# A change to a kernel

A Trainium2 kernel in Tile. Each change is traced through the code before it is run; then its result is given, and at the end why.

## The inputs

From the reference program:

~~~python
D_MODEL = 1024
BATCH = 1
SEQ = 512
DEPTH = 1
HEAD_DIM = 64
N_DIFF_HEADS = D_MODEL // 256
DIFF_WIDTH = N_DIFF_HEADS * 2 * HEAD_DIM
N_NAT_HEADS = D_MODEL // 128
NAT_WIDTH = N_NAT_HEADS * HEAD_DIM
MIX_WIDTH = DIFF_WIDTH + NAT_WIDTH
GRID_W = 64
NAT_KH_MAX = 8
NAT_KW = 16
Q_BLOCK = 128
N_EXPERTS = 32
TOP_K = 4
D_FF_EXPERT = D_MODEL
SWIGLU_LIMIT = 7.0
SWIGLU_ALPHA = 1.702
MOE_BLOCK = 128
RMS_EPS = 1e-6
kernel_name = "hybrid_diffattn_natten_moe_encoder"
_drawn_inputs = setup_inputs
def setup_inputs(seed: int = 0) -> dict:
    key = jax.random.key(seed)
    ks = jax.random.split(key, 24)
    f32 = jnp.float32
    D, F = D_MODEL, D_FF_EXPERT
    n = lambda k, shape, s: jax.random.normal(k, shape, f32) * s
    return {
        "x": n(ks[0], (BATCH, SEQ, D), 1.0),
        "c": n(ks[1], (BATCH, D), 1.0),
        "w_ada": n(ks[2], (DEPTH, D, 6 * D), 0.5 * D ** -0.5),
        "b_ada": n(ks[3], (DEPTH, 6 * D), 0.02),
        "g_pre_mix": 1.0 + n(ks[4], (DEPTH, D), 0.02),
        "g_post_mix": 1.0 + n(ks[5], (DEPTH, D), 0.02),
        "w_in": n(ks[6], (DEPTH, D, 3 * MIX_WIDTH), D ** -0.5),
        "w_out": n(ks[7], (DEPTH, MIX_WIDTH, D), MIX_WIDTH ** -0.5),
        "lam_q1": n(ks[8], (DEPTH, HEAD_DIM), 0.1),
        "lam_k1": n(ks[9], (DEPTH, HEAD_DIM), 0.1),
        "lam_q2": n(ks[10], (DEPTH, HEAD_DIM), 0.1),
        "lam_k2": n(ks[11], (DEPTH, HEAD_DIM), 0.1),
        "g_subln": 1.0 + n(ks[12], (DEPTH, 2 * HEAD_DIM), 0.02),
        "nat_rpb": n(ks[13], (DEPTH, N_NAT_HEADS, 2 * NAT_KH_MAX - 1, 2 * NAT_KW - 1), 0.02),
        "g_pre_ffn": 1.0 + n(ks[14], (DEPTH, D), 0.02),
        "g_post_ffn": 1.0 + n(ks[15], (DEPTH, D), 0.02),
        "w_router": n(ks[16], (DEPTH, D, N_EXPERTS), D ** -0.5),
        "b_router": n(ks[17], (DEPTH, N_EXPERTS), 0.01),
        "w1": n(ks[18], (DEPTH, N_EXPERTS, D, 2 * F), D ** -0.5),
        "b1": n(ks[19], (DEPTH, N_EXPERTS, 2 * F), 0.01),
        "w2": n(ks[20], (DEPTH, N_EXPERTS, F, D), F ** -0.5),
        "b2": n(ks[21], (DEPTH, N_EXPERTS, D), 0.01),
    }
def setup_inputs(seed=0):
    import zlib
    import numpy as np
    out = dict(_drawn_inputs(seed))
    spreads = {}
    factors = {'g_pre_mix': 4.667,
     'g_post_mix': 4.234,
     'lam_k1': 6.26,
     'lam_q2': 6.278,
     'g_subln': 3.871,
     'nat_rpb': 8.0,
     'g_post_ffn': 8.0,
     'b_router': 3.171,
     'b1': 8.0,
     'b2': 8.0}
    for name, (base, spread) in spreads.items():
        noise = np.random.default_rng([zlib.crc32(name.encode()), seed]).standard_normal(out[name].shape)
        drawn = base * np.exp(spread * noise) if base else spread * noise
        out[name] = __import__('jax').numpy.asarray(drawn.astype(out[name].dtype))
    for name, factor in factors.items():
        out[name] = (out[name] * factor).astype(out[name].dtype)
    return out
~~~

## The kernel

This version passes the check below. Parts that the changes do not touch are left out, as marked.

~~~python
from contextlib import ExitStack
import concourse.bass as bass
import concourse.tile as tile
from concourse import mybir
from concourse._compat import with_exitstack
from concourse.masks import make_identity
F32 = mybir.dt.float32
F32R = mybir.dt.float32r
BF16 = mybir.dt.bfloat16
I32 = mybir.dt.int32
U32 = mybir.dt.uint32
AF = mybir.ActivationFunctionType
ALU = mybir.AluOpType
AX = mybir.AxisListType
PSUM = bass.MemoryType.PSUM
DRAM = bass.MemoryType.DRAM
P = 128
D = 1024
L = 512
KT = D // P
NT = L // P
NE = 32
TOPK = 4
EPS = 1e-6
NEG = -1.0e30
LAM_INIT = 0.2
MAXOVER = 16
RING_A = 4
RING_B = 4
NDYN = 2
@with_exitstack
def encoder_layer(ctx: ExitStack, tc: tile.TileContext, x, c, w_ada, b_ada, g_pre_mix, g_post_mix,
# ... lines 33 to 35 left out
    ENG = mybir.EngineType
    xr = x[0].rearrange("(r i c) d -> i r c d", r=8, i=4)
    outr = out[0].rearrange("(r i c) d -> i r c d", r=8, i=4)
    cp = ctx.enter_context(tc.tile_pool(name="cp", bufs=1))
    rawa = ctx.enter_context(tc.tile_pool(name="rawa", bufs=RING_A))
    drp = ctx.enter_context(tc.tile_pool(name="drp", bufs=1, space=DRAM))
    def split(hi, lo, src):
        nc.scalar.activation(hi, src, AF.Copy)
        nc.vector.tensor_tensor(out=lo, in0=src, in1=hi.bitcast(F32), op=ALU.subtract)
    def rsqrt(v, y, h, q):
        nc.vector.tensor_scalar(y.bitcast(I32), v.bitcast(I32), -0.5, 1597463007.0, ALU.mult, ALU.add)
        nc.vector.tensor_scalar(h, v, -0.5, None, ALU.mult)
        yield 1
        for i in range(3):
            nc.vector.tensor_mul(q, y, y)
            nc.vector.tensor_mul(q, q, h)
            nc.vector.scalar_tensor_tensor(out=v if i == 2 else y, in0=q, scalar=1.5, in1=y, op0=ALU.add, op1=ALU.mult)
            yield 1
    def rstd(pool, ss):
        n = ss.shape[-1]
        nc.vector.tensor_scalar(ss, ss, 1.0 / D, EPS, ALU.mult, ALU.add)
        w = pool.tile([P, 3, n], F32, name="rq")
        for _ in rsqrt(ss, w[:, 0, :], w[:, 1, :], w[:, 2, :]):
            pass
# ... lines 60 to 62 left out
    class Feed:
        def __init__(self):
            self.items, self.ready, self.n = [], [], 0
        def add(self, name, *srcs, ring=0):
            self.items.append((name, srcs, ring))
        def load(self):
# ... lines 69 to 72 left out
            w = rings[ring].tile([P, 2048], F32, tag="raw%d" % ring, name="raw")
# ... lines 74 to 87 left out
        def take(self, name):
            got, w = self.ready.pop(0)
            assert got == name, (got, name)
            return w
    feed = Feed()
    def add_ada(n):
        for h in range(2):
            feed.add("ada%d" % n, adaw[:, h * 4:h * 4 + 4, n * 512:(n + 1) * 512])
    def add_in(kind, g):
        col = (1536 if g >= 2 else 0) + (g % 2) * 256 + {"q": 0, "k": 512, "v": 1024}[kind]
        feed.add("%s%d" % (kind, g), winv[:, :, col:col + 256])
# ... lines 99 to 111 left out
    ident = cp.tile([P, P], F32, name="ident")
    make_identity(nc, ident)
    mod_d = drp.tile([4, 4 * D], F32, name="mod_d")
    x1 = cp.tile([P, NT, D], F32, name="x1")
    mixT = x1.rearrange("p t (k q) -> p k t q", k=KT)
    with ExitStack() as m:
        k1 = m.enter_context(tc.tile_pool(name="k1", bufs=1))
        k2 = m.enter_context(tc.tile_pool(name="k2", bufs=2))
        k3 = m.enter_context(tc.tile_pool(name="k3", bufs=3))
        pp = m.enter_context(tc.tile_pool(name="pp", bufs=2, space=PSUM))
        m.enter_context(tc.manual_schedule(engines={ENG.PE, ENG.SP}))
        st = m.enter_context(tc.tile_pool(name="st", bufs=1))
        rows = st.tile([4 * KT, P], F32, name="rows")
        for t in range(NT):
            nc.sync.dma_start(x1[:, t, :], xr[t])
            if t == 0:
                for n, src in enumerate((c[0], b_ada[0, D:2 * D], b_ada[0, 0:D], g_pre_mix[0])):
# ... lines 129 to 131 left out
        hTh = k1.tile([P, KT, L], F32R, name="hTh")
        hTl = k1.tile([P, KT, L], F32R, name="hTl")
        cz = k1.tile([P, KT, 32], F32, name="cz")
        def ada_chunk(n, tag):
            ps = pp.tile([P, 512], F32, tag=tag, name="adaps")
            for hk in range(2):
                wv = feed.take("ada%d" % n).rearrange("p (k n) -> p k n", k=4)
                for k in range(4):
                    nc.tensor.matmul(ps[k * 32:k * 32 + 32, :], cz[:, hk * 4 + k, :], wv[:, k, :],
                                     start=(hk == 0), stop=(hk == 1), skip_group_check=True)
                feed.load()
            part = k2.tile([P, 512], F32, name="part", bufs=1)
            nc.scalar.activation(part, ps, AF.Copy)
            return part
        if True:
            cps = pp.tile([P, 4, KT], F32, tag="O", name="cps")
            nc.tensor.transpose(cps.rearrange("p a k -> p (a k)"), rows, ident[:4 * KT, :4 * KT])
            cols = st.tile([P, 4, KT], F32, name="cols")
            nc.vector.tensor_copy(cols, cps)
            sg = st.tile([P, KT], F32, name="sg")
# ... lines 152 to 155 left out
            ss = st.tile([P, 2, NT], F32, name="ss")
            rs = st.tile([P, NT], F32, name="rs")
            for i in range(NT):
                for j in range(2):
                    jk = k2.tile([P, L], F32, tag="s0", name="jk", bufs=3)
# ... lines 161 to 163 left out
            def xturn(i):
                xt = x1[:, i, :]
                nc.vector.tensor_scalar_mul(xt, xt, rs[:, i:i + 1])
                for q in range(2):
                    tp = pp.tile([P, 4, P], F32, tag="T", name="tp")
                    for j in range(4):
                        k = 4 * q + j
                        nc.tensor.transpose(tp[:, j, :], xt[:, k * P:(k + 1) * P], ident)
                    nc.scalar.activation(xnT[:, 4 * q:4 * q + 4, i, :], tp, AF.Copy)
            ones = st.tile([P, 1], F32, name="ones")
            nc.gpsimd.memset(ones, 1.0)
            gs = st.tile([P, KT], F32, name="gs")
            sh = st.tile([P, KT], F32, name="sh")
            def modcol(n, hs, dst):
                part = ada_chunk(n, "mm")
                mcol = pp.tile([P, 4], F32, tag="O", name="mcol")
                for j in range(4):
                    nc.tensor.matmul(mcol[:, j:j + 1], part[:, j * P:(j + 1) * P], ones, start=True, stop=True)
                nc.vector.tensor_tensor(out=dst[:, hs], in0=mcol, in1=cols[:, 1 if dst is gs else 2, hs], op=ALU.add)
                if dst is gs:
                    nc.vector.scalar_tensor_tensor(out=gs[:, hs], in0=gs[:, hs], scalar=1.0, in1=cols[:, 3, hs],
                                                   op0=ALU.add, op1=ALU.mult)
            for hf in range(2):
                hs = slice(hf * 4, hf * 4 + 4)
                modcol(2 + hf, hs, gs)
                if hf == 0:
# ... lines 190 to 199 left out
        pi = k1.tile([P, 1], I32, name="pi")
        ci = k1.tile([P, 1], I32, name="ci")
        pf = k1.tile([P, 1], F32, name="pf")
        cf = k1.tile([P, 1], F32, name="cf")
        nc.gpsimd.iota(pi, pattern=[[0, 1]], base=0, channel_multiplier=1)
        nc.vector.tensor_scalar(ci, pi, 15, None, ALU.bitwise_and)
        nc.vector.tensor_copy(pf, pi)
        nc.vector.tensor_copy(cf, ci)
        posq = k1.tile([P, 1], F32, name="posq")
        nc.vector.tensor_scalar_mul(pf, pf, 4.0)
        nc.vector.scalar_tensor_tensor(out=posq, in0=cf, scalar=-3.0, in1=pf, op0=ALU.mult, op1=ALU.add)
        dist = k1.tile([P, 7 * P], F32, name="dist")
        nc.gpsimd.iota(dist.rearrange("p (a r c) -> p a r c", a=7, r=8), pattern=[[-16, 7], [-64, 8], [-1, 16]], base=48,
                       channel_multiplier=0, allow_small_or_imprecise_dtypes=True)
        nc.vector.tensor_scalar(dist, dist, posq, None, ALU.add)
        nc.vector.scalar_tensor_tensor(out=dist, in0=dist, scalar=-1.0, in1=dist, op0=ALU.mult, op1=ALU.max)
        mask = k1.tile([P, 7 * P], F32, name="mask")
        mlo = k1.tile([P, 3], F32, name="mlo")
        nc.vector.tensor_scalar(mlo[:, 0:1], cf, 8.0, None, ALU.add)
        nc.vector.tensor_scalar(mlo[:, 1:2], cf, -8.0, 0.0, ALU.add, ALU.max)
        nc.vector.tensor_scalar(mlo[:, 2:3], cf, 8.0, 8.0, ALU.min, ALU.add)
        wnd = k2.tile([P, 7 * P], F32, tag="tab", name="wnd", bufs=3)
        MOFF = (0, 3 * P, 5 * P)
        for n, nb in ((0, 3), (1, 2), (2, 2)):
            sl = slice(MOFF[n], MOFF[n] + nb * P)
            nc.gpsimd.iota(wnd[:, sl].rearrange("p (a r c) -> p a r c", a=nb, r=8), pattern=[[16, nb], [0, 8], [1, 16]],
                           base=0, channel_multiplier=0, allow_small_or_imprecise_dtypes=True)
            nc.vector.tensor_scalar(wnd[:, sl], wnd[:, sl], mlo[:, n:n + 1], None, ALU.subtract)
            nc.vector.tensor_scalar(mask[:, sl], wnd[:, sl], 0.0, NEG, ALU.is_lt, ALU.mult)
            nc.vector.tensor_scalar(wnd[:, sl], wnd[:, sl], 16.0, NEG, ALU.is_ge, ALU.mult)
            nc.vector.tensor_add(mask[:, sl], mask[:, sl], wnd[:, sl])
        lv = k2.tile([P, 4, 64], F32, tag="s0", name="lv", bufs=3)
        for n, a in enumerate((lam_q1, lam_k1, lam_q2, lam_k2)):
            nc.gpsimd.dma_start(lv[:, n, :], bass.AP(a.tensor, a.offset, [[0, P], [1, 64]]))
        le = k1.tile([P, 2], F32, name="le")
        lj = k1.tile([P, 64], F32, name="lj")
# ... lines 236 to 238 left out
        en = k1.tile([P, 2], F32, name="en")
        ei = k1.tile([P, 2], I32, name="ei")
        er = k1.tile([P, 2], F32, name="er")
        nc.vector.tensor_scalar(en, le, 1.4426950408889634, 127.0, ALU.mult, ALU.min)
        nc.vector.tensor_scalar(ei, en, -126.0, None, ALU.max)
        nc.vector.tensor_copy(en, ei)
        nc.vector.scalar_tensor_tensor(out=er, in0=en, scalar=-0.693359375, in1=le, op0=ALU.mult, op1=ALU.add)
        nc.vector.scalar_tensor_tensor(out=er, in0=en, scalar=2.12194440e-4, in1=er, op0=ALU.mult, op1=ALU.add)
        nc.vector.tensor_scalar(er, er, -1.0, 1.0, ALU.max, ALU.min)
        nc.vector.tensor_scalar_mul(le, er, 1.0 / 40320)
        for cf_ in (1.0 / 5040, 1.0 / 720, 1.0 / 120, 1.0 / 24, 1.0 / 6, 0.5, 1.0):
# ... lines 250 to 253 left out
        lam2 = k1.tile([P, 2], F32, name="lam2")
# ... lines 255 to 257 left out
        onesr = k1.tile([P, P], F32R, name="onesr")
        nc.gpsimd.memset(onesr.bitcast(F32), 1.0 / P)
        gsub = k1.tile([P, 1], F32, name="gsub")
        nc.gpsimd.dma_start(gsub, g_subln[0].rearrange("(p o) -> p o", o=1))
        nc.vector.tensor_scalar_mul(gsub, gsub, 1.0 - LAM_INIT)
        RW = 1536
        rpb_d = drp.tile([8, 16, 64], F32, name="rpb_d")
        rpb_q = drp.tile([8, P * RW], F32, name="rpb_q")
        rz = k1.tile([P, 64], F32, name="rz")
        def rpb_rows():
            nc.gpsimd.memset(rz, 0.0)
            for h in range(8):
                nc.gpsimd.dma_start(rz[h * 16:h * 16 + 15, 16:47], nat_rpb[0, h])
            nc.gpsimd.dma_start(rpb_d.rearrange("h r u -> (h r) u"), rz)
        def rpb_skew(h):
            nc.sync.dma_start(bass.AP(rpb_q.tensor, rpb_q.offset + h * P * RW, [[16 * RW + 64, 8], [RW + 1, 16], [1, 1024]]),
                                bass.AP(rpb_d.tensor, rpb_d.offset + h * 1024, [[0, 8], [0, 16], [1, 1024]]))
        def win(name):
            w = feed.take(name)
            wh = k2.tile([P, KT, 256], F32R, tag="wh", name="wh")
            wl = k2.tile([P, KT, 256], F32R, tag="wl", name="wl")
            wv = w.rearrange("p (k n) -> p k n", k=KT)
            for hs in (slice(0, 4), slice(4, 8)):
                split(wh[:, hs, :], wl[:, hs, :], wv[:, hs, :])
            feed.load()
            return wh, wl
        def three(ps, ah, al, bh, bl, k, n):
            nc.tensor.matmul(ps, ah, bh, start=(k == 0), stop=False)
            nc.tensor.matmul(ps, al, bh, start=False, stop=False)
            nc.tensor.matmul(ps, ah, bl, start=False, stop=(k == n - 1))
        vals, qks = {}, {}
        def subln(h):
            def tmp(tag, bufs):
                return k2.tile([P, NT, P], F32, tag=tag, name="sub", bufs=bufs)
# ... lines 292 to 294 left out
            sqh = k2.tile([P, NT, P], F32R, tag="sqh", name="sqh", bufs=1)
            sql = k2.tile([P, NT, P], F32R, tag="sql", name="sql", bufs=1)
# ... lines 297 to 299 left out
            ps = pp.tile([P, NT, P], F32, tag="T", name="ps")
            nc.tensor.matmul(ps, onesr, sqh, start=True, stop=False)
            nc.tensor.matmul(ps, onesr, sql, start=False, stop=True)
            nc.vector.tensor_scalar(v, ps, EPS, None, ALU.add)
            y, hh, q = tmp("sy", 1), tmp("sqh", 1), tmp("sql", 1)
# ... lines 305 to 309 left out
        def stream():
            def half(ps, w, mt, kk):
                cs = slice(mt * P, (mt + 1) * P)
                for k in range(4 * kk, 4 * kk + 4):
                    three(ps, w[0][:, k, cs], w[1][:, k, cs], hTh[:, k, :], hTl[:, k, :], k, KT)
            def ada(n):
                part = ada_chunk(n, "mm")
                nc.gpsimd.dma_start(mod_d[:, (n - 4) * 512:(n - 3) * 512],
                                    part.rearrange("(q r) n -> q r n", q=4)[:, 0, :])
            wv = win("v0")
            wq = win("q0")
            for g in range(4):
                vh = k2.tile([P, NT, 256], F32R, name="vh")
                vl = k2.tile([P, NT, 256], F32R, name="vl")
                for t in range(NT):
                    ps = pp.tile([P, 512], F32, tag="mm", name="ps")
                    ts = slice(t * P, (t + 1) * P)
                    for k in range(KT):
                        three(ps[:, :256], hTh[:, k, ts], hTl[:, k, ts], wv[0][:, k, :], wv[1][:, k, :], k, KT)
                    split(vh[:, t, :], vl[:, t, :], ps[:, :256])
                    yield False
                vals[g] = (vh, vl)
                wk = win("k%d" % g)
                for mt in range(2):
                    qk = []
                    for n, w in enumerate((wq, wk)):
                        ps = pp.tile([P, 512], F32, tag="mm", name="ps")
                        half(ps, w, mt, 0)
                        yield False
                        half(ps, w, mt, 1)
                        qh = k2.tile([P, L], F32R, tag="qh%d" % n, name="qh")
                        ql = k2.tile([P, L], F32R, tag="ql%d" % n, name="ql")
# ... lines 342 to 353 left out
                        if n == 0:
                            yield False
                    qks[2 * g + mt] = qk
                    yield True
                    ada(4 + 2 * g + mt)
                    yield False
        def softmax_num(S, T, ncol, mx, sums, tag):
            s = k2.tile([P, L], F32, tag=tag, name="s", bufs=3)
            s = s[:, :ncol]
            nc.vector.tensor_tensor_reduce(out=s, in0=S, in1=T, scale=-1.0, scalar=3.0e38, op0=ALU.add, op1=ALU.min,
                                           accum_out=mx)
            nc.scalar.activation(s, s, AF.Exp, bias=mx, scale=-1.0, accum_out=sums)
            return s
        def scores(qk, r, qt, ks):
            qh, ql, kh, kl = qk
            S = pp.tile([P, 512], F32, tag="S", name="S")
            n = ks.stop - ks.start
            q = slice(qt * P, (qt + 1) * P)
            three(S[:, :n], qh[r, q], ql[r, q], kh[r, ks], kl[r, ks], 0, 1)
            return S[:, :n]
        tabs = {}
        class Diff:
            halves = {}
            def __init__(self, tau, qt):
                self.tau, self.qt, self.key = tau, qt, tau
            def table(self):
                tab = tabs[self.key] = k2.tile([P, 7 * P], F32, tag="tab", name="tab", bufs=3)
                nc.gpsimd.tensor_scalar_mul(tab, dist, -(2.0 ** (-2 * (self.tau + 1))))
            def score(self):
                qt, tab = self.qt, tabs[self.key]
                mx = k3.tile([P, 2], F32, name="mx", bufs=4)
                sm = k3.tile([P, 2], F32, name="sm", bufs=4)
                pm = []
                for mm in range(2):
                    S = scores(qks[self.tau], slice(mm * 64, mm * 64 + 64), qt, slice(0, L))
                    pm.append(softmax_num(S, tab[:, (3 - qt) * P:(3 - qt) * P + L], L, mx[:, mm:mm + 1], sm[:, mm:mm + 1],
                                          "s%d" % mm))
                nc.vector.reciprocal(sm, sm)
# ... lines 392 to 396 left out
            def turn(self):
                if self.qt % 2 == 0:
                    Diff.halves[self.tau, self.qt // 2] = (k2.tile([P, 4, 256], F32R, name="pth"),
                                                           k2.tile([P, 4, 256], F32R, name="ptl"))
                pth, ptl = Diff.halves[self.tau, self.qt // 2]
                tp = pp.tile([P, 4, P], F32, tag="T", name="tp")
                for j in range(4):
                    nc.tensor.transpose(tp[:, j, :], self.p[:, j * P:(j + 1) * P], ident)
                qs = slice((self.qt % 2) * P, (self.qt % 2 + 1) * P)
                split(pth[:, :, qs], ptl[:, :, qs], tp)
            def value(self):
                if self.qt % 2 == 0:
                    return
                hf, tau = self.qt // 2, self.tau
                es = slice((tau % 2) * P, (tau % 2 + 1) * P)
                vh, vl = vals[tau // 2]
                pth, ptl = Diff.halves.pop((tau, hf))
                O = pp.tile([P, 512], F32, tag="O", name="O")
                for j in range(4):
                    three(O[:, :256], vh[:, j, es], vl[:, j, es], pth[:, j, :], ptl[:, j, :], j, 4)
                nc.scalar.activation(mixT[:, tau, 2 * hf:2 * hf + 2], O[:, :256].rearrange("p (t q) -> p t q", t=2), AF.Copy)
        SPAN = ((0, 2, 3 * P), (0, 3, 0), (1, 3, 0), (2, 2, 5 * P))
        class Nat:
            def __init__(self, tau, n):
                self.tau, self.hh, self.hf = tau, n // 2, n % 2
                self.h = (tau - 4) * 2 + self.hh
                self.key = 4 + self.h
            def table(self):
                rb = k2.tile([P, 8, 64], F32, name="rb", bufs=1)
                nc.gpsimd.dma_start(rb, bass.AP(rpb_q.tensor, rpb_q.offset + self.h * P * RW + 7 * 64 + 15,
                                                [[RW, P], [64, 8], [1, 64]]))
                tab = tabs[self.key] = k2.tile([P, 7 * P], F32, tag="tab", name="tab", bufs=3)
                for n, (off, lo) in enumerate(((0, 0), (3 * P, 16), (5 * P, 0))):
                    nb = 3 if n == 0 else 2
                    sl = slice(off, off + nb * P)
                    nc.gpsimd.tensor_tensor(
                        out=tab[:, sl].rearrange("p (a r c) -> p a r c", a=nb, r=8),
                        in0=mask[:, sl].rearrange("p (a r c) -> p a r c", a=nb, r=8),
                        in1=rb[:, :, lo:lo + nb * 16].rearrange("p r (a c) -> p a r c", a=nb), op=ALU.add)
            def score(self):
                hh, hf = self.hh, self.hf
                self.p = []
                mx = k3.tile([P, 2], F32, name="mx", bufs=4)
                sm = k3.tile([P, 2], F32, name="sm", bufs=4)
                for qq in range(2):
                    j0, nb, off = SPAN[2 * hf + qq]
                    S = scores(qks[self.tau], slice(hh * 64, hh * 64 + 64), 2 * hf + qq, slice(j0 * P, (j0 + nb) * P))
                    self.p.append(softmax_num(S, tabs[self.key][:, off:off + nb * P], nb * P, mx[:, qq:qq + 1],
                                              sm[:, qq:qq + 1], "s%d" % qq))
                nc.vector.reciprocal(sm, sm)
                for qq in range(2):
                    nc.vector.tensor_scalar_mul(self.p[qq], self.p[qq], sm[:, qq:qq + 1])
            def turn(self):
                pth, ptl = self.pt = (k2.tile([P, 4, 256], F32R, name="pth"), k2.tile([P, 4, 256], F32R, name="ptl"))
                for qq in range(2):
                    j0, nb, off = SPAN[2 * self.hf + qq]
                    tp = pp.tile([P, 4, P], F32, tag="T", name="tp")
                    for j in range(nb):
                        nc.tensor.transpose(tp[:, j, :], self.p[qq][:, j * P:(j + 1) * P], ident)
                    qs = slice(qq * P, (qq + 1) * P)
                    jl = j0 - self.hf
                    split(pth[:, jl:jl + nb, qs], ptl[:, jl:jl + nb, qs], tp[:, :nb, :])
            def value(self):
# ... lines 460 to 462 left out
                hcol = (tau % 2) * 2 + hh
                es = slice(hcol * 64, hcol * 64 + 64)
                O = pp.tile([P, 512], F32, tag="O", name="O")
                both, one = ((0, 1), 2) if hf == 0 else ((1, 2), 0)
                for n, j in enumerate(both):
                    three(O[:64, :256], vh[:, hf + j, es], vl[:, hf + j, es], pth[:, j, :], ptl[:, j, :], n, 3)
                qs = slice(P, 2 * P) if hf == 0 else slice(0, P)
                three(O[:64, qs], vh[:, hf + one, es], vl[:, hf + one, es], pth[:, one, qs], ptl[:, one, qs], 2, 3)
                nc.scalar.activation(mixT[hh * 64:hh * 64 + 64, tau, 2 * hf:2 * hf + 2],
# ... lines 472 to 476 left out
        def project(n=None):
            nonlocal tiles
            while n is None or n > 0:
                ready = next(b, None)
                if ready is None:
                    return
                tiles += ready
                if n is None and ready:
                    return
                n = None if n is None else n - 1
# ... lines 487 to 517 left out
    rings.append(ctx.enter_context(tc.tile_pool(name="rawb", bufs=RING_B)))
    wp = ctx.enter_context(tc.tile_pool(name="wp", bufs=4))
    xp = ctx.enter_context(tc.tile_pool(name="xp", bufs=1))
    gf = xp.tile([P, D], F32, name="gf")
    sel = xp.tile([P, NT, NE], BF16, name="sel")
    gate = xp.tile([P, NT, NE], F32, name="gate")
    over_i = xp.tile([P, MAXOVER + 1], I32, name="over_i")
    h2_d = drp.tile([L, D], F32, name="h2_d")
    def dyn(w, n, cut):
        def src():
            return cut(w[0, bass.ds(over_reg[n], 1)])
        return src
# ... lines 530 to 551 left out
    def bcast(eng, dst, src, n=D):
        eng.dma_start(dst, bass.AP(src.tensor, src.offset, [[0, P], [1, n]]))
    with ExitStack() as m:
        o1 = m.enter_context(tc.tile_pool(name="o1", bufs=1))
        o2 = m.enter_context(tc.tile_pool(name="o2", bufs=2))
        op = m.enter_context(tc.tile_pool(name="op", bufs=2, space=PSUM))
        m.enter_context(tc.manual_schedule(engines={ENG.PE, ENG.SP}))
        wo = []
        for q in range(4):
            w = feed.take("wo")
            wh = wp.tile([P, 2048], F32R, tag="wh", name="wh")
            wl = wp.tile([P, 2048], F32R, tag="wl", name="wl")
            split(wh, wl, w)
            wo.append((wh, wl))
        msum = o1.tile([P, 4, 32], F32, name="msum")
        mb = o1.tile([P, 32], F32, name="mb")
        mod_r = drp.tile([4 * D], F32, name="mod_r")
# ... lines 569 to 573 left out
        gp = o1.tile([P, D], F32, name="gp")
        a2 = o1.tile([P, D], F32, name="a2")
        s2 = o1.tile([P, D], F32, name="s2")
        for n, (dst, g) in enumerate(((gp, g_post_mix), (s2, None), (a2, g_pre_ffn), (gf, g_post_ffn))):
            bcast(nc.sync, dst, mod_r[n * D:(n + 1) * D])
            if g is None:
                continue
            gv = o1.tile([P, D], F32, tag="tmp", name="gv")
            bcast(nc.sync, gv, g[0])
            if n == 2:
                nc.gpsimd.tensor_scalar_add(dst, dst, 1.0)
            nc.gpsimd.tensor_mul(dst, dst, gv)
        wr = o1.tile([P, KT, NE], F32, name="wr")
        wrh = o1.tile([P, KT, NE], F32R, name="wrh")
        wrl = o1.tile([P, KT, NE], F32R, name="wrl")
        nc.sync.dma_start(wr, w_router[0].rearrange("(k p) e -> p k e", p=P))
        split(wrh, wrl, wr)
        br = o1.tile([P, NE], F32, name="br")
        nc.sync.dma_start(br, bass.AP(b_router.tensor, b_router.offset, [[0, P], [1, NE]]))
        for _ in range(RING_A + RING_B):
            feed.load()
        h2s = {}
        def project_out(t):
            mix = op.tile([P, D], F32, tag="mix", name="mix")
            mhl = []
            for q in range(2):
                mh = o2.tile([P, 4, P], F32R, tag="mh", name="mh", bufs=3)
                ml = o2.tile([P, 4, P], F32R, tag="ml", name="ml", bufs=3)
                split(mh, ml, mixT[:, 4 * q:4 * q + 4, t])
                mhl.append((mh, ml))
            nc.gpsimd.dma_start(x1[:, t, :], xr[t])
            st = o2.tile([P, 4], F32, name="st")
            for n in range(2):
                ps = mix[:, n * 512:(n + 1) * 512]
                for k in range(KT):
                    wh, wl = wo[k // 2]
                    mh, ml = mhl[k // 4]
                    sl = slice((k % 2) * D + n * 512, (k % 2) * D + n * 512 + 512)
                    nc.tensor.matmul(ps, mh[:, k % 4, :], wh[:, sl], start=(k == 0), stop=False)
                    nc.tensor.matmul(ps, ml[:, k % 4, :], wh[:, sl], start=False, stop=False)
                    nc.tensor.matmul(ps, mh[:, k % 4, :], wl[:, sl], start=False, stop=(k == KT - 1))
            h2 = o2.tile([P, D], F32, tag="h2", name="h2")
            for n in range(2):
# ... lines 617 to 620 left out
            tmp = o1.tile([P, D], F32, tag="tmp", name="tmp")
            for n in range(2):
                ns = slice(n * 512, (n + 1) * 512)
                nc.vector.scalar_tensor_tensor(out=tmp[:, ns], in0=mix[:, ns], scalar=st[:, 0:1], in1=gp[:, ns], op0=ALU.mult,
                                               op1=ALU.mult)
                nc.vector.tensor_add(x1[:, t, ns], x1[:, t, ns], tmp[:, ns])
                nc.scalar.activation(h2[:, ns], x1[:, t, ns], AF.Square, accum_out=st[:, 2 + n:3 + n])
            nc.vector.tensor_add(st[:, 2:3], st[:, 2:3], st[:, 3:4])
            rstd(o2, st[:, 2:3])
            for n in range(2):
                ns = slice(n * 512, (n + 1) * 512)
                nc.vector.scalar_tensor_tensor(out=h2[:, ns], in0=x1[:, t, ns], scalar=st[:, 2:3], in1=a2[:, ns], op0=ALU.mult,
                                               op1=ALU.mult)
                nc.vector.tensor_add(h2[:, ns], h2[:, ns], s2[:, ns])
            nc.gpsimd.dma_start(h2_d[t * P:(t + 1) * P, :], h2)
            h2s[t] = h2
        def route(t):
            h2 = h2s.pop(t)
            lg = op.tile([P, NE], F32, tag="lg", name="lg")
            for q in range(2):
                tp = op.tile([P, 4, P], F32, tag="T", name="tp")
                hh = o2.tile([P, 4, P], F32R, tag="hh", name="hh")
                hl = o2.tile([P, 4, P], F32R, tag="hl", name="hl")
                for j in range(4):
                    k = q * 4 + j
                    nc.tensor.transpose(tp[:, j, :], h2[:, k * P:(k + 1) * P], ident)
                split(hh, hl, tp)
                for j in range(4):
                    k = q * 4 + j
                    nc.tensor.matmul(lg, hh[:, j, :], wrh[:, k, :], start=(k == 0), stop=False)
                    nc.tensor.matmul(lg, hl[:, j, :], wrh[:, k, :], start=False, stop=False)
                    nc.tensor.matmul(lg, hh[:, j, :], wrl[:, k, :], start=False, stop=(k == KT - 1))
            lo = o2.tile([P, NE], F32, name="lo")
            nc.vector.tensor_add(lo, lg, br)
            m8 = o2.tile([P, 8], F32, name="m8")
            nc.vector.max(m8, lo)
            gt = o2.tile([P, NE], F32, name="gt")
            ngt = o2.tile([P, 1], F32, name="ngt")
            eq = o2.tile([P, 2, 16 + NE], F32, name="eq")
            nc.gpsimd.memset(eq, 0.0)
            nc.vector.tensor_scalar(gt, lo, m8[:, 3:4], None, ALU.is_gt, ALU.add, accum_out=ngt)
            nc.vector.tensor_scalar(eq[:, 0, 16:], lo, m8[:, 3:4], None, ALU.is_equal)
            e0 = o2.tile([P, NE], F32, name="e0")
            nc.vector.tensor_copy(e0, eq[:, 0, 16:])
            a = 0
            for s in (1, 2, 4, 8, 16):
                nc.vector.tensor_add(eq[:, 1 - a, 16:], eq[:, a, 16:], eq[:, a, 16 - s:16 + NE - s])
                a = 1 - a
            nc.vector.tensor_scalar(eq[:, a, 16:], eq[:, a, 16:], ngt, 4.0, ALU.add, ALU.is_le)
            nc.vector.tensor_mul(e0, e0, eq[:, a, 16:])
            nc.vector.tensor_add(sel[:, t, :], gt, e0)
            nm = o2.tile([P, 1], F32, name="nm")
            nc.vector.tensor_scalar_mul(nm, m8[:, 0:1], -1.0)
            nc.scalar.activation(lo, lo, AF.Exp, bias=nm)
            gsum = o2.tile([P, 1], F32, name="gsum")
            nc.vector.scalar_tensor_tensor(out=lo, in0=lo, scalar=1.0, in1=sel[:, t, :], op0=ALU.mult, op1=ALU.mult,
                                           accum_out=gsum)
            nc.vector.reciprocal(gsum, gsum)
            nc.vector.tensor_scalar_mul(gate[:, t, :], lo, gsum)
        for t in range(NT):
            project_out(t)
            if t:
                route(t - 1)
        route(NT - 1)
    y_d = drp.tile([TOPK * L, D], F32, name="y_d")
    with ExitStack() as m:
        e1 = m.enter_context(tc.tile_pool(name="e1", bufs=1))
        e2 = m.enter_context(tc.tile_pool(name="e2", bufs=2))
        e3 = m.enter_context(tc.tile_pool(name="e3", bufs=4))
        ph = m.enter_context(tc.tile_pool(name="ph", bufs=4, space=PSUM))
        py = m.enter_context(tc.tile_pool(name="py", bufs=1, space=PSUM))
        pt = m.enter_context(tc.tile_pool(name="pt", bufs=2, space=PSUM))
        tri = e1.tile([P, P], BF16, name="tri")
        allone = e1.tile([P, P], BF16, name="allone")
        nc.gpsimd.memset(allone, 1.0)
        nc.gpsimd.memset(tri, 1.0)
        nc.gpsimd.affine_select(out=tri, in_=tri, pattern=[[1, P]], compare_op=ALU.is_gt, fill=0.0, base=0,
                                channel_multiplier=-1)
        slotno = e1.tile([P, P], BF16, name="slotno")
        nc.gpsimd.iota(slotno, pattern=[[1, P]], base=0, channel_multiplier=0, allow_small_or_imprecise_dtypes=True)
        auxc = e1.tile([P, NT, 2], BF16, name="auxc")
        nc.gpsimd.iota(auxc[:, :, 0], pattern=[[0, NT]], base=0, channel_multiplier=1, allow_small_or_imprecise_dtypes=True)
        nc.gpsimd.iota(auxc[:, :, 1], pattern=[[P, NT]], base=-4096, channel_multiplier=0, allow_small_or_imprecise_dtypes=True)
        erow = e1.tile([P, NE], F32, name="erow")
        nc.gpsimd.iota(erow, pattern=[[1, NE]], base=0, channel_multiplier=0, allow_small_or_imprecise_dtypes=True)
        rowe = e1.tile([P, 2], F32, name="rowe")
        nc.gpsimd.memset(rowe, -1.0)
        for r in range(4):
            nc.gpsimd.iota(rowe[r * NE:(r + 1) * NE, r // 2:r // 2 + 1], pattern=[[0, 1]], base=0, channel_multiplier=1,
                           allow_small_or_imprecise_dtypes=True)
        zrow = e1.tile([P, P], F32, name="zrow")
        nc.gpsimd.memset(zrow, 0.0)
        gx = e1.tile([P, D], F32, name="gx")
        nc.gpsimd.memset(gx, 0.0)
        bias = e1.tile([P, 1536], F32R, name="bias")
        for n in range(2):
            bt = e1.tile([P, 768], F32, tag="g", name="bt")
            for r in range(2):
                lo, hi = slice(r * NE, (r + 1) * NE), slice((2 + r) * NE, (3 + r) * NE)
                nc.gpsimd.dma_start(bt[lo], b1[0, :, n * 768:(n + 1) * 768])
                if n == 0:
                    nc.gpsimd.dma_start(bt[hi, :512], b1[0, :, 1536:2048])
                    nc.gpsimd.dma_start(bt[hi, 512:], b2[0, :, 0:256])
                else:
# ... lines 725 to 727 left out
            for r in (1, 3):
                rs = slice(r * NE, (r + 1) * NE)
                nc.vector.tensor_tensor(out=bs[rs], in0=bt[rs], in1=bs[rs].bitcast(F32), op=ALU.subtract)
        ps = pt.tile([P, 512], F32, tag="tp", name="ps")
        for t in range(NT):
            for u in range(t):
                nc.tensor.matmul(ps[:, t * NE:(t + 1) * NE], allone, sel[:, u, :], start=(u == 0), stop=False)
            nc.tensor.matmul(ps[:, t * NE:(t + 1) * NE], tri, sel[:, t, :], start=(t == 0), stop=True)
        for u in range(NT):
            nc.tensor.matmul(ps[:, NT * NE:(NT + 1) * NE], allone, sel[:, u, :], start=(u == 0), stop=(u == NT - 1))
        pos = e1.tile([P, NT, NE], F32, name="pos")
        cnt = e1.tile([P, NE], F32, name="cnt")
# ... lines 740 to 743 left out
        auxr = e1.tile([P, NT, NE, 4], BF16, name="auxr")
        def prefix(src, shape):
            buf = [e1.tile(shape[:-1] + [16 + NE], F32, name="pf%d" % i) for i in range(2)]
            for b in buf:
                nc.gpsimd.memset(b, 0.0)
            nc.vector.tensor_copy(buf[0][..., 16:], src)
            a = 0
            for s in (1, 2, 4, 8, 16):
                nc.vector.tensor_add(buf[1 - a][..., 16:], buf[a][..., 16:], buf[a][..., 16 - s:16 + NE - s])
                a = 1 - a
            return buf[a][..., 16:]
        def destinations():
            rank = prefix(sel, [P, NT, NE])
            nc.vector.tensor_scalar(auxr[:, :, :, 0], rank, -1.0, float(L), ALU.add, ALU.mult)
            grest = e1.tile([P, NT, NE], F32, tag="pw", name="grest")
            nc.vector.tensor_copy(auxr[:, :, :, 1], gate)
            nc.vector.tensor_tensor(out=grest, in0=gate, in1=auxr[:, :, :, 1], op=ALU.subtract)
            nc.vector.tensor_copy(auxr[:, :, :, 2], grest)
            nc.vector.tensor_tensor(out=auxr[:, :, :, 3], in0=grest, in1=auxr[:, :, :, 2], op=ALU.subtract)
        over_e = e1.tile([P, MAXOVER], F32, name="over_e")
        over_b = e1.tile([P, MAXOVER], F32, name="over_b")
        def further_blocks():
            nblk = e1.tile([P, NE], F32, name="nblk")
            ntmp = e1.tile([P, NE], F32, name="ntmp")
# ... lines 768 to 772 left out
            uno = e1.tile([P, MAXOVER, NE], F32, tag="y", name="uno")
            nc.gpsimd.iota(uno, pattern=[[1, MAXOVER], [0, NE]], base=0, channel_multiplier=0,
                           allow_small_or_imprecise_dtypes=True)
            endb = bass.AP(ends.tensor, ends.offset, [ends.ap[0], [0, MAXOVER], ends.ap[-1]])
            nblb = bass.AP(nblk.tensor, nblk.offset, [nblk.ap[0], [0, MAXOVER], nblk.ap[-1]])
            before = e1.tile([P, MAXOVER, NE], F32, tag="g", name="before")
# ... lines 779 to 783 left out
            nc.vector.tensor_scalar(over_b, over_b, 1.0, 128.0, ALU.add, ALU.mult)
            nc.vector.tensor_scalar(over_i[:, :MAXOVER], over_e, NE - 1.0, None, ALU.min)
            nc.vector.tensor_scalar(over_i[:, MAXOVER:], ends[:, NE - 1:NE], float(NDYN), None, ALU.max)
        def further(ecol, bcol):
            pick = e1.tile([P, NE], F32, name="pick")
            nc.vector.tensor_scalar(pick, erow, ecol, None, ALU.is_equal)
            pw = e1.tile([P, NT, NE], F32, name="pw")
            posu = e2.tile([P, NT], F32, name="posu")
            auxu = e2.tile([P, NT, 4], BF16, name="auxu")
            auxf = e1.tile([P, NT, 4], F32, name="auxf")
# ... lines 794 to 802 left out
        class Unit:
            def __init__(self, posu, auxu, ecol):
                self.posu, self.auxu, self.ecol, self.gxb = posu, auxu, ecol, gx
            def slots(self):
                self.oh = e2.tile([P, NT, P], BF16, name="oh", bufs=1)
                for t in range(NT):
                    nc.vector.tensor_scalar(self.oh[:, t, :], slotno, self.posu[:, t:t + 1], None, ALU.is_equal)
                self.sl = e3.tile([P, 2, P], F32R, name="sl")
                for h in range(2):
                    nc.vector.tensor_scalar(self.sl[:, h, :], zrow, rowe[:, h:h + 1], self.ecol, ALU.add, ALU.is_equal)
            def gather(self):
                ps = pt.tile([P, 512], F32, tag="tp", name="ps")
                for t in range(NT):
                    nc.tensor.matmul(ps[:, :2], self.oh[:, t, :], auxc[:, t, :], start=(t == 0), stop=(t == NT - 1))
                ls = e2.tile([P, 2], F32, name="ls")
                nc.scalar.activation(ls, ps[:, :2], AF.Copy)
                ri = e2.tile([P, 1], I32, name="ri")
                self.rf = e2.tile([P, 1], F32, name="rf")
                nc.gpsimd.tensor_scalar(self.rf, ls[:, 0:1], 4096.0, ls[:, 1:2], ALU.add, ALU.add)
                nc.gpsimd.tensor_copy(ri, self.rf)
                nc.gpsimd.indirect_dma_start(self.gxb, None, h2_d, bass.IndirectOffsetOnAxis(ap=ri.bitcast(U32), axis=0),
                                             bounds_check=L - 1, oob_is_err=False)
            def dest(self):
                ps = pt.tile([P, 512], F32, tag="tp", name="ps")
                for t in range(NT):
                    nc.tensor.matmul(ps[:, :4], self.oh[:, t, :], self.auxu[:, t, :], start=(t == 0), stop=(t == NT - 1))
                ls = e2.tile([P, 4], F32, name="ld")
                nc.scalar.activation(ls, ps[:, :4], AF.Copy)
                self.yi = e3.tile([P, 1], I32, name="yi")
                self.gt = e3.tile([P, 1], F32, name="gt")
                nc.gpsimd.tensor_scalar(self.yi, self.rf, ls[:, 0:1], None, ALU.add)
                nc.gpsimd.tensor_scalar(self.gt, ls[:, 1:2], ls[:, 2:3], ls[:, 3:4], ALU.add, ALU.add)
            def xt(self, q):
                if q == 0:
                    self.xh = e2.tile([P, KT, P], F32R, name="xh")
                    self.xl = e2.tile([P, KT, P], F32R, name="xl")
                self.turn(self.gxb, self.xh, self.xl, q)
            def gt_(self, q):
                if q == 0:
                    self.gh = e1.tile([P, KT, P], F32R, tag="gTh", name="gh")
                    self.gl = e1.tile([P, KT, P], F32R, tag="gTl", name="gl")
                self.turn(self.g, self.gh, self.gl, q)
            def turn(self, src, hi, lo, q):
                tp = pt.tile([P, 4, P], F32, tag="tp", name="tp")
                for j in range(4):
                    k = q * 4 + j
                    nc.tensor.transpose(tp[:, j, :], src[:, k * P:(k + 1) * P], ident)
                split(hi[:, q * 4:q * 4 + 4, :], lo[:, q * 4:q * 4 + 4, :], tp)
            def up(self, k, wh, wl):
                if k == 0:
                    self.hp = [ph.tile([P, 512], F32, tag="hp", name="hp") for _ in range(4)]
                    for n in range(4):
                        nc.tensor.matmul(self.hp[n], self.sl[:, n // 3, :], bias[:, n % 3 * 512:(n % 3 + 1) * 512], start=True,
                                         stop=False)
                for a, w in ((self.xh, wh), (self.xl, wh), (self.xh, wl)):
                    for n in range(4):
                        nc.tensor.matmul(self.hp[n], a[:, k, :], w[:, n * 512:(n + 1) * 512], start=False,
                                         stop=(k == KT - 1 and w is wl))
            def glu_a(self, n):
                if n == 0:
                    self.g = e1.tile([P, D], F32, tag="g", name="g")
                gs = self.g[:, n * 256:(n + 1) * 256]
                hv = self.hp[n].rearrange("p (f two) -> p f two", two=2)
                self.lin = e2.tile([P, 256], F32, name="lin", bufs=1)
                self.sg = e2.tile([P, 256], F32, name="sg", bufs=1)
                nc.vector.tensor_scalar(gs, hv[:, :, 0], 7.0, None, ALU.min)
                nc.scalar.activation(self.sg, gs, AF.Sigmoid, scale=1.702)
                nc.vector.tensor_scalar(self.lin, hv[:, :, 1], 7.0, -7.0, ALU.min, ALU.max)
            def glu_b(self, n):
                gs = self.g[:, n * 256:(n + 1) * 256]
                nc.vector.scalar_tensor_tensor(out=gs, in0=self.lin, scalar=1.0, in1=gs, op0=ALU.add, op1=ALU.mult)
                nc.vector.tensor_mul(gs, gs, self.sg)
            def down(self, q, wh, wl):
                if q == 0:
                    self.yp = py.tile([P, D], F32, tag="yp", name="yp")
                    for n in range(2):
                        nc.tensor.matmul(self.yp[:, n * 512:(n + 1) * 512], self.sl[:, 1, :],
                                         bias[:, (n + 1) * 512:(n + 2) * 512], start=True, stop=False)
                for j in range(2):
                    k = 2 * q + j
                    for a, w in ((self.gh, wh), (self.gl, wh), (self.gh, wl)):
                        for n in range(2):
                            nc.tensor.matmul(self.yp[:, n * 512:(n + 1) * 512], a[:, k, :],
                                             w[:, j * D + n * 512:j * D + (n + 1) * 512], start=False,
                                             stop=(k == KT - 1 and w is wl))
            def scatter(self):
                y = e1.tile([P, D], F32, tag="y", name="y")
                nc.scalar.activation(y, self.yp, AF.Copy, scale=self.gt)
                nc.gpsimd.indirect_dma_start(y_d, bass.IndirectOffsetOnAxis(ap=self.yi.bitcast(U32), axis=0), y, None,
                                             bounds_check=TOPK * L - 1, oob_is_err=False)
        un = {}
        for e in range(NE):
            un[e] = Unit(pos[:, :, e], auxr[:, :, e, :], erow[:, e:e + 1])
        parts = {}
        def prepare_hi(i):
            if i < len(steps):
                w = feed.take(i)
                wh = wp.tile([P, 2048], F32R, tag="wh", name="wh")
                nc.scalar.activation(wh, w, AF.Copy)
                parts[i] = (w, wh)
        def prepare_lo(i):
            if i < len(steps):
                w, wh = parts[i]
                wl = wp.tile([P, 2048], F32R, tag="wl", name="wl")
                nc.vector.tensor_tensor(out=wl, in0=w, in1=wh.bitcast(F32), op=ALU.subtract)
                parts[i] = (wh, wl)
                feed.load()
        LEAD = 3
        with tc.manual_schedule():
# ... lines 912 to 924 left out
            for n in range(NDYN):
                over_reg[NE + n] = nc.sync.value_load(over_i[0:1, n:n + 1], min_val=0, max_val=NE - 1)
            for i, (e, s) in enumerate(steps):
                cur, old = un.get(e), un.get(e - 1)
# ... lines 929 to 963 left out
        with tc.For_i(NDYN, n_over, 1) as u:
            er = nc.sync.value_load(over_i[0:1, bass.ds(u, 1)], min_val=0, max_val=NE - 1)
            ecol = e1.tile([P, 1], F32, name="ecol")
            bcol = e1.tile([P, 1], F32, name="bcol")
# ... lines 968 to 975 left out
            def pair(src):
                w = rings[1].tile([P, 2048], F32, tag="raw1", name="raw")
                nc.sync.dma_start(w if len(src.shape) == 2 else w.rearrange("p (k n) -> p k n", k=2), src)
                wh = wp.tile([P, 2048], F32R, tag="wh", name="wh")
                wl = wp.tile([P, 2048], F32R, tag="wl", name="wl")
                split(wh, wl, w)
                return wh, wl
# ... lines 983 to 987 left out
            uu.gt_(0)
            uu.gt_(1)
            for q in range(4):
                uu.down(q, *pair(w2[0, bass.ds(er, 1), q * 256:(q + 1) * 256, :].rearrange("o (k p) n -> p (o k) n", p=P)))
            uu.scatter()
    with ExitStack() as m:
        f4 = m.enter_context(tc.tile_pool(name="f4", bufs=3))
        f2 = m.enter_context(tc.tile_pool(name="f2", bufs=2))
        for t in range(NT):
            ys = []
            for k in range(TOPK):
                y = f4.tile([P, D], F32, tag="yk%d" % k, name="yk")
                nc.sync.dma_start(y, y_d[k * L + t * P:k * L + (t + 1) * P, :])
                ys.append(y)
            st = f2.tile([P, 2], F32, name="st")
            for k in range(1, TOPK):
                for n in range(2):
                    ns = slice(n * 512, (n + 1) * 512)
                    nc.vector.tensor_add(ys[0][:, ns], ys[0][:, ns], ys[k][:, ns])
            for n in range(2):
                ns = slice(n * 512, (n + 1) * 512)
                nc.scalar.activation(ys[1][:, ns], ys[0][:, ns], AF.Square, accum_out=st[:, n:n + 1])
            nc.vector.tensor_add(st[:, 0:1], st[:, 0:1], st[:, 1:2])
            rstd(f2, st[:, 0:1])
            o = f2.tile([P, D], F32, name="o")
            for n in range(2):
                ns = slice(n * 512, (n + 1) * 512)
                nc.vector.scalar_tensor_tensor(out=ys[0][:, ns], in0=ys[0][:, ns], scalar=st[:, 0:1], in1=gf[:, ns],
                                               op0=ALU.mult, op1=ALU.mult)
                nc.vector.tensor_add(o[:, ns], ys[0][:, ns], x1[:, t, ns])
            nc.scalar.dma_start(outr[t], o)
_INS = ['x', 'c', 'w_ada', 'b_ada', 'g_pre_mix', 'g_post_mix', 'w_in', 'w_out', 'lam_q1', 'lam_k1', 'lam_q2', 'lam_k2',
        'g_subln', 'nat_rpb', 'g_pre_ffn', 'g_post_ffn', 'w_router', 'b_router', 'w1', 'b1', 'w2', 'b2']
_OUTS = [((1, L, D), 'float32')]
def kernel(**inputs):
# ... lines 1023 to 1026 left out
    from concourse.bass_utils import run_bass_kernel_spmd as _run
    nc = _bacc.Bacc("TRN2", target_bir_lowering=False, num_devices=1)
    arrays, args = {}, []
    for name in _INS:
        a = _np.ascontiguousarray(inputs[name])
        arrays[f"in_{name}_dram"] = a
        args.append(nc.dram_tensor(f"in_{name}_dram", a.shape, _mybir.dt.from_np(a.dtype), kind="ExternalInput").ap())
    for i, (shape, dtype) in enumerate(_OUTS):
        dt = _mybir.dt.from_np(_np.dtype(dtype))
        args.append(nc.dram_tensor(f"out_{i}_dram", shape, dt, kind="ExternalOutput").ap())
# ... lines 1037 to 1041 left out
~~~

## The check

Each version is built for the chip and then run in the instruction-level simulator with its race detector on. The run must end, and the outputs must be finite and agree with the reference within bounds. A version can fail by a data race, a semaphore race, a deadlock, NaN or inf, wrong values, a read of memory that it has not written, or a refusal by the build. The simulator fills memory that was never written with NaN and refuses most reads of bytes that still belong to an earlier tile. Tile gives a tile its slot at its first write; tiles of one tag take their slots in the order in which the code first writes them, while other ready work may be reordered; a deadlock over slots is found when the kernel is built. The race detector takes semaphore waits and drains, with what follows from them, as order. Queue order serves between TensorE's matmuls and transposes, except in the row-tile case below; on another engine it does not order a compute instruction's write after an earlier compute instruction's read, whatever the distance. It also counts as data races, when nothing orders them, two engines on one PSUM bank and 32-partition quadrant, reads included; two matmuls from different row tiles of one tiling mode into one bank and quadrant; and two Pool instructions in which different Q7 cores both read or both write the same 16 partitions, the cores being counted from each operand's start partition. A wait on an engine's compute instruction covers its earlier compute instructions. Most reads of SBUF or PSUM bytes last written under another tensor's name are refused, padding included.

## Change 1, to the kernel above

~~~diff
--- before.py
+++ after.py
@@ -682,7 +682,7 @@
             if t:
                 route(t - 1)
         route(NT - 1)
-    y_d = drp.tile([TOPK * L, D], F32, name="y_d")
+    y_d = drp.tile([L + P, D], F32, name="y_d")
     with ExitStack() as m:
         e1 = m.enter_context(tc.tile_pool(name="e1", bufs=1))
         e2 = m.enter_context(tc.tile_pool(name="e2", bufs=2))
@@ -712,6 +712,9 @@
         nc.gpsimd.memset(zrow, 0.0)
         gx = e1.tile([P, D], F32, name="gx")
         nc.gpsimd.memset(gx, 0.0)
+        for t in range(5): nc.gpsimd.dma_start(y_d[t*P:(t+1)*P],gx)
+        trash = e1.tile([P,1],F32,name="trash")
+        nc.gpsimd.iota(trash, pattern=[[0,1]], base=L, channel_multiplier=1, allow_small_or_imprecise_dtypes=True)
         bias = e1.tile([P, 1536], F32R, name="bias")
         for n in range(2):
             bt = e1.tile([P, 768], F32, tag="g", name="bt")
@@ -830,7 +833,7 @@
                 nc.scalar.activation(ls, ps[:, :4], AF.Copy)
                 self.yi = e3.tile([P, 1], I32, name="yi")
                 self.gt = e3.tile([P, 1], F32, name="gt")
-                nc.gpsimd.tensor_scalar(self.yi, self.rf, ls[:, 0:1], None, ALU.add)
+                nc.gpsimd.tensor_scalar(self.yi, self.rf, trash, None, ALU.min)
                 nc.gpsimd.tensor_scalar(self.gt, ls[:, 1:2], ls[:, 2:3], ls[:, 3:4], ALU.add, ALU.add)
             def xt(self, q):
                 if q == 0:
@@ -889,7 +892,8 @@
                 y = e1.tile([P, D], F32, tag="y", name="y")
                 nc.scalar.activation(y, self.yp, AF.Copy, scale=self.gt)
                 nc.gpsimd.indirect_dma_start(y_d, bass.IndirectOffsetOnAxis(ap=self.yi.bitcast(U32), axis=0), y, None,
-                                             bounds_check=TOPK * L - 1, oob_is_err=False)
+                                             bounds_check=L + P - 1, oob_is_err=True,
+ compute_op=ALU.add)
         un = {}
         for e in range(NE):
             un[e] = Unit(pos[:, :, e], auxr[:, :, e, :], erow[:, e:e + 1])
@@ -994,16 +998,9 @@
         f4 = m.enter_context(tc.tile_pool(name="f4", bufs=3))
         f2 = m.enter_context(tc.tile_pool(name="f2", bufs=2))
         for t in range(NT):
-            ys = []
-            for k in range(TOPK):
-                y = f4.tile([P, D], F32, tag="yk%d" % k, name="yk")
-                nc.sync.dma_start(y, y_d[k * L + t * P:k * L + (t + 1) * P, :])
-                ys.append(y)
+            ys=[f4.tile([P, D], F32, tag="yk%d" % k, name="yk") for k in range(2)]
+            nc.sync.dma_start(ys[0], y_d[t * P:(t + 1) * P, :])
             st = f2.tile([P, 2], F32, name="st")
-            for k in range(1, TOPK):
-                for n in range(2):
-                    ns = slice(n * 512, (n + 1) * 512)
-                    nc.vector.tensor_add(ys[0][:, ns], ys[0][:, ns], ys[k][:, ns])
             for n in range(2):
                 ns = slice(n * 512, (n + 1) * 512)
                 nc.scalar.activation(ys[1][:, ns], ys[0][:, ns], AF.Square, accum_out=st[:, n:n + 1])
~~~

### Trace

1. The diff, hunk by hunk.
 - Hunk 1: `y_d` shrinks from [2048, 1024] to [640, 1024] F32 in DRAM pool `drp`.
 - Hunk 2: five Pool DMAs copy `gx` (e1, [128, 1024]) into `y_d`. A new e1 tile `trash` [128, 1] F32 is filled by iota.
 - Hunk 3: `self.yi` becomes min(`self.rf`, `trash`) and no longer uses `ls[:, 0:1]`.
 - Hunk 4: the scatter gets bound 639, `oob_is_err=True` and `compute_op=ALU.add`.
 - Hunk 5: the last stage loads one tile `yk0` per t instead of four, allocates `yk1` without a load, and drops the adds.

2. Size of `y_d`: L + P = 512 + 128 = 640 rows. The zeroing loop `for t in range(5)` writes rows 0..127, 128..255, 256..383, 384..511 and 512..639. That is every row, once each. The source [128, 1024] matches the slice [128, 1024] and both are F32, so no cast takes place. An accumulate reads its destination, so any row left unwritten would bring NaN; none is left.

3. Is `gx` zero when the five copies read it? `nc.gpsimd.memset(gx, 0.0)` stands directly before them. Tile records the memset as writer and the DMAs as readers, so a wait on the memset precedes each. The next writer of `gx` is the gather, `nc.gpsimd.indirect_dma_start(self.gxb, None, h2_d, ...)` with `self.gxb = gx`. That is a write after the five reads of the same tile, and the DMA completions order it. The copies carry zeros on every schedule that respects these tile dependencies.

4. `trash`: iota with pattern [[0, 1]], base 512 and channel_multiplier 1 gives 512 + p, so 512 on partition 0 and 639 on partition 127. These are exact in F32, and the write is to SBUF. Its neighbours on Pool are the `gx` DMAs before it and `bias` work after it; it shares no bytes with either. All its operands start at partition 0, so core k owns the same 16 partitions in the iota and in the later read. It is written under the name `trash` before `dest` reads it, both in the unrolled units and in the `For_i` body, while e1 is open. The growth is a few dozen bytes per partition, so no sum is made.

5. What is `rf` on a used slot? `gather` sums over t the product of `oh[:, t, :]` and `auxc[:, t, :]`. A slot s holding token 128t + p gets ls = (p, 128t - 4096). For t = 0 the second value is -4096, for t = 2 it is -3840, for t = 3 it is -3712. All are multiples of 128 of magnitude at most 32*128, so exact in BF16. Then rf = p + 4096 + 128t - 4096 = the token: first 0, middle 300 = 44 + 4096 - 3840, last 511. The smallest `trash` is 512, so min returns the token.

6. On an empty slot every column of `oh` is zero, so ls = (0, 0) and rf = 4096. Min with 512 + s gives 512 + s, between 512 and 639. No index exceeds 639, which is `bounds_check=L + P - 1`. Does `oob_is_err=True` ever fire? The maximum of min(rf, 512 + s) is 639, so it cannot.

7. Duplicate indices within one scatter would lose additions, as the Trainium skill's page DMA: Bandwidth & Descriptors warns. In one unit the slots hold distinct tokens of one expert, because `tri` gives exclusive prefix positions. Empty slots go to 512 + s, distinct per partition, and never coincide with a token. All 128 indices are unique.

8. The operand form: `nc.gpsimd.tensor_scalar(self.yi, self.rf, trash, None, ALU.min)` has in0 [P, 1] F32 in SBUF, a [P, 1] F32 pointer scalar in SBUF and an I32 output. No PSUM is touched, and the sibling line with `ls` has the same structure. Integer conversion of values up to 639 is exact. `rf` has two slots, and `dest` read it before the change as well.

9. What lands in trash rows? `gt` is the sum of ls[:, 1:4], zero for an empty slot, so y = 0 * yp. `gx` there holds either zeros or an earlier token's row, since the gather skips index 4096 > 511. yp is finite, and 0 is added. Rows 512..639 are never read by the last stage in any case.

10. Are two scatters ordered? Units e and e + 1 both hit tokens that chose both experts, and both hit 512 + s. The same page warns that an accumulate's destination is not held between its read and its write, so the earlier completion must be awaited. Both calls name `y_d` whole as output, so the tile history has a write after a write between each pair, the five zero copies included. DMAs have logical processors of their own in the vector clock, so Pool program order does not stand in for that wait. Besides, `y = e1.tile(..., tag="y", ...)` sits in a pool with bufs=1. The activation writing y for unit e + 1 must wait until scatter e has finished reading y, and the full count of that DMA means its data has landed. That chain is scatter e complete, activation e + 1, scatter e + 1, so it orders them even apart from the `y_d` history.

11. The first scatter against the zero copies: no y slot chain links these. The dependency is the output `y_d` written by plain DMAs and then by the indirect one. In addition, the gather of unit 0 writes `gx` after the copies have read it, and so waits for their completion. The first scatter depends on that gather through transposes and matmuls. This closes it a second way.

12. Further units: `NDYN` = 2 static ones and the `For_i` body use the same `scatter`. Their lines in `further` are left out. If an unused one selects nothing, rf = 4096 and the zero gate apply again. The loop's back edge is a full barrier by default, and the y slot chain remains inside.

13. Is the accumulate legal? It is issued from Pool, the software generator, F32 to F32, and the page places accumulation there. The SBUF source and DRAM destination suit a scatter.

14. Removed work: the four loads per t and six adds. Each token gets exactly four experts, so y_d[token] = 0 + four gated rows, the old sum in expert order. Rounding differs only at F32 level. The load of `ys[0]` reads `y_d` rows t*128..t*128+127 after the last scatter, a read after write on one DRAM tile, with the scheduler tracking it across queues.

15. `ys[1]` is first written by the Square activation in both halves and never read, so no unwritten read occurs. The tags yk0 and yk1 have 3 slots each; on t = 3 slot 0 is reused after t = 0's readers. No cycle forms, since those readers depend only on earlier t.

16. `auxr[:, :, :, 0]` is still computed and multiplied in `dest`, only unread. The matmul of 4 columns still writes ls fully, and the gate columns 1..3 are unchanged.

17. Weighing: no fault was found. The riskiest new access is the read-modify-write of `y_d` by successive scatters, closed by the shared `y_d` write history and by `y = e1.tile([P, D], F32, tag="y", name="y")` with a single slot. The remaining doubt is the builder's treatment of `compute_op` on an indirect DMA. The forecast is that the version passes.

Verdict before the run: it passes the check (chance of passing: 84 in 100).

### Result

The version passed the check.

## Why change 1 passed

A near version read memory that it had not written, or went out of bounds:

~~~text
IndexError: indirect indices [4096] address outside the 2199552-element indirect tensor and the bounds check lets them through
~~~

From that version to this one:

~~~diff
--- before.py
+++ after.py
@@ -683,5 +683,5 @@
                 route(t - 1)
         route(NT - 1)
-    y_d = drp.tile([TOPK * L+100, D], F32, name="y_d")
+    y_d = drp.tile([L + P, D], F32, name="y_d")
     with ExitStack() as m:
         e1 = m.enter_context(tc.tile_pool(name="e1", bufs=1))
@@ -713,4 +713,7 @@
         gx = e1.tile([P, D], F32, name="gx")
         nc.gpsimd.memset(gx, 0.0)
+        for t in range(5): nc.gpsimd.dma_start(y_d[t*P:(t+1)*P],gx)
+        trash = e1.tile([P,1],F32,name="trash")
+        nc.gpsimd.iota(trash, pattern=[[0,1]], base=L, channel_multiplier=1, allow_small_or_imprecise_dtypes=True)
         bias = e1.tile([P, 1536], F32R, name="bias")
         for n in range(2):
@@ -831,5 +834,5 @@
                 self.yi = e3.tile([P, 1], I32, name="yi")
                 self.gt = e3.tile([P, 1], F32, name="gt")
-                nc.gpsimd.tensor_scalar(self.yi, self.rf, ls[:, 0:1], None, ALU.add)
+                nc.gpsimd.tensor_scalar(self.yi, self.rf, trash, None, ALU.min)
                 nc.gpsimd.tensor_scalar(self.gt, ls[:, 1:2], ls[:, 2:3], ls[:, 3:4], ALU.add, ALU.add)
             def xt(self, q):
@@ -890,5 +893,5 @@
                 nc.scalar.activation(y, self.yp, AF.Copy, scale=self.gt)
                 nc.gpsimd.indirect_dma_start(y_d, bass.IndirectOffsetOnAxis(ap=self.yi.bitcast(U32), axis=0), y, None,
-                                             bounds_check=100000, oob_is_err=True,
+                                             bounds_check=L + P - 1, oob_is_err=True,
  compute_op=ALU.add)
         un = {}
@@ -996,14 +999,7 @@
         f2 = m.enter_context(tc.tile_pool(name="f2", bufs=2))
         for t in range(NT):
-            ys = []
-            for k in range(TOPK):
-                y = f4.tile([P, D], F32, tag="yk%d" % k, name="yk")
-                nc.sync.dma_start(y, y_d[k * L + t * P:k * L + (t + 1) * P, :])
-                ys.append(y)
+            ys=[f4.tile([P, D], F32, tag="yk%d" % k, name="yk") for k in range(2)]
+            nc.sync.dma_start(ys[0], y_d[t * P:(t + 1) * P, :])
             st = f2.tile([P, 2], F32, name="st")
-            for k in range(1, TOPK):
-                for n in range(2):
-                    ns = slice(n * 512, (n + 1) * 512)
-                    nc.vector.tensor_add(ys[0][:, ns], ys[0][:, ns], ys[k][:, ns])
             for n in range(2):
                 ns = slice(n * 512, (n + 1) * 512)
~~~

The easiest place to break is the index of an empty slot. Such a slot has an all-zero column in `oh`, so `ls` is (0, 0) and `rf` is 4096. The near version adds `ls[:, 0:1]`, which is zero there, and keeps 4096. Its `y_d` has 4 * 512 + 100 = 2148 rows, or 2199552 elements, the size in the message. `bounds_check=100000` lets index 4096 through, hence the IndexError.

Here `nc.gpsimd.tensor_scalar(self.yi, self.rf, trash, None, ALU.min)` turns 4096 into 512 + s, at most 639, the last row of `y_d = drp.tile([L + P, D], F32, name="y_d")`. A token, at most 511, is left alone. The limit `L + P - 1` equals the tile's last row, so nothing is out of bounds. This rule comes from the code and the message.

The accumulate needs three more things. The five `dma_start` copies zero all 640 rows first; the near version lacks them, and what it would have read next is not run. The page on DMA requires indices unique within one DMA and a wait for the earlier accumulate. The first holds because tokens of one expert differ and `trash` differs per partition. The second follows from the dependencies on `y_d` and from the single slot of tag `y`.

The trace in hindsight. The forecast was right. Steps 5 and 6 decided it: tokens end at 511, an empty slot gives 4096, and the min puts it between 512 and 639. Recounted, 5 * 128 = 640 rows, 44 + 4096 - 3840 = 300, and the near tile's 2148 * 1024 = 2199552 elements all agree. One detail of step 14 is too strong: a token in a further block is added after the first blocks of all 32 experts, so its four rows need not be summed in expert order as before; this changes only F32 rounding. One load per t also remains of the four. No step that bears on the verdict is false.

The pass settles the doubt left in step 17, whether the builder takes `compute_op` on the indirect DMA; it says nothing of a chip run. Steps 10 and 11 rest on printed lines, the `y` slot chain and the `gx` reads. Step 12 leans on the left-out body of `further` for the extra units.

To carry over. When an indirect scatter becomes an accumulate into a smaller tensor, compute the index of an empty slot and compare it with the tensor's rows and `bounds_check`. Then check that every reachable row is initialised, that indices are unique within each DMA, and that successive accumulates wait for each other.
